# A change to a kernel

A Trainium2 kernel in raw Bass for eight cores. Each change is traced through the code before it is run; then its result is given, and at the end why.

## The inputs

From the reference program:

~~~python
D_MODEL = 2048
BATCH = 4
SEQ = 2048
DEPTH = 1
DEC_BATCH = 128
DEC_SEQ = 4
PAST_LEN = 16384
MIX_WIDTH = D_MODEL
C_CONV = MIX_WIDTH // 2
C_POOL = MIX_WIDTH - C_CONV
CONV_HEADS = 8
CONV_HEAD_DIM = C_CONV // CONV_HEADS
CONV_WIDTH = 31
POOL_WINDOWS = (2, 4, 8, 16)
N_POOL_GROUPS = len(POOL_WINDOWS)
POOL_GROUP = C_POOL // N_POOL_GROUPS
MAX_WINDOW = max(POOL_WINDOWS)
D_FF = 4 * D_MODEL
N_META = 16
EPS = 1e-6
def setup_inputs(seed: int = 0) -> dict:
    key = jax.random.key(seed)
    ks = jax.random.split(key, 20)
    f32 = jnp.float32
    n = lambda k, s, sc: jax.random.normal(k, s, f32) * sc
    return {
        "x_prompt": n(ks[0], (BATCH, SEQ, D_MODEL), 1.0),
        "x_sample": n(ks[1], (DEC_BATCH, DEC_SEQ, D_MODEL), 1.0),
        "state_conv": n(ks[2], (DEPTH, DEC_BATCH, CONV_WIDTH - 1, C_CONV), 0.5),
        "state_pool": n(ks[3], (DEPTH, DEC_BATCH, MAX_WINDOW - 1, C_POOL), 1.0),
        "meta_tokens": n(ks[4], (N_META, D_MODEL), 1.0),
        "norm_mix_g": 1.0 + n(ks[5], (DEPTH, D_MODEL), 0.02),
        "w_in": n(ks[6], (DEPTH, D_MODEL, 2 * C_CONV + C_POOL), D_MODEL ** -0.5),
        "w_dw": n(ks[7], (DEPTH, CONV_WIDTH, C_CONV), CONV_WIDTH ** -0.5),
        "b_dw": n(ks[8], (DEPTH, C_CONV), 0.02),
        "conv_ln_g": 1.0 + n(ks[9], (DEPTH, C_CONV), 0.02),
        "conv_ln_b": n(ks[10], (DEPTH, C_CONV), 0.02),
        "w_pool": n(ks[11], (DEPTH, N_POOL_GROUPS, POOL_GROUP, POOL_GROUP), POOL_GROUP ** -0.5),
        "pool_scale": 1.0 + n(ks[12], (DEPTH, C_POOL), 0.1),
        "w_out": n(ks[13], (DEPTH, C_CONV + C_POOL, D_MODEL), (C_CONV + C_POOL) ** -0.5),
        "norm_ffn_g": 1.0 + n(ks[14], (DEPTH, D_MODEL), 0.02),
        "w_up": n(ks[15], (DEPTH, D_MODEL, D_FF), D_MODEL ** -0.5),
        "w_down": n(ks[16], (DEPTH, D_FF, D_MODEL), D_FF ** -0.5),
        "final_norm_g": 1.0 + n(ks[17], (D_MODEL,), 0.02),
    }
~~~

## The kernel

This version passes the check below. Parts that the changes do not touch are left out, as marked.

~~~python
import contextlib
import numpy as np
import concourse.bass as bass
import concourse.mybir as mybir
from concourse.bass_utils import run_bass_kernel_spmd
F32 = mybir.dt.float32
BF16 = mybir.dt.bfloat16
AF = mybir.ActivationFunctionType
ALU = mybir.AluOpType
D = 2048
NPR = 1024
NH = 30
NS = 64
NSEQ = 16
PC = NH + NPR
NCOL = PC + NS
NTOK = NPR + NS
CC = 1024
DFF = 8192
EPS = 1e-6
WINDOWS = (2, 4, 8, 16)
UW = 1608
RW = 1600
XW = PC + NSEQ * 19
NR = 9
ARENA_BYTES = 212800
def bc(ap, dims):
    return bass.AP(ap.tensor, ap.offset, [list(ap.ap[0])] + [list(d) for d in dims])
TB = [(0, 512), (512, 512), (1024, 94)]
TBK = [(0, 512), (512, 512), (1024, 64)]
NG, GF = 4, 16
CA, CB0, CC0 = (448, 640), (0, 320), (320, 128)
PASS_A = [(960, 128), (448, 512)]
ROWS_C = [(0, 4), (4, 4), (8, 4), (12, 3), (15, 1)]
NLATE = 7
def up_blocks(g, f):
    return (1, 2, 0) if (g, f) == (NG - 1, GF - 1) else (0, 1, 2)
FIRST = [("g", 0), ("a", 0), ("g", 1), ("a", 1), ("g", 2)]
MAIN = [("x", 7), ("x", 6), ("cv", 0), ("g", 3), ("ln", 0), ("a", 3), ("cv", 1), ("x", 5), ("ln", 1), ("g", 4),
# ... lines 40 to 42 left out
CHUNKS = FIRST + [("a", 2)] + [it for it in MAIN if it[0] in "gax"]
MIXED = [("a", 2, 0), ("g", 0, 2), ("a", 2, 1), ("a", 0, 2), ("g", 1, 2), ("a", 1, 2), ("g", 2, 2), ("a", 2, 2)]
ROW = {"a": 0, "g": CC, "x": 2 * CC}
GATE_ORDER = [(j, tb) for tb in range(3) for j in range(3)] + [(j, tb) for j in range(3, 8) for tb in range(3)]
def build():
    nc = bass.Bass("TRN2", target_bir_lowering=False)
    dr = lambda n, s, k="ExternalInput": nc.dram_tensor(n, s, F32, kind=k).ap()
    xs0_d = dr("xs0", [8, 128, 1024])
    xs1_d = dr("xs1", [8, 128, 1024])
    xs2_d = dr("xs2", [128, 16 * 94])
    xr_d = dr("xr", [4, 128, 4 * NTOK])
    win_d = dr("w_in", [24, 128, D])
    wout_d = dr("w_out", [16, 128, D])
# ... lines 56 to 61 left out
    i32_d = dr("i32", [128, 32])
    uch_d = dr("uch", [8, 128, NSEQ * 34])
    xph_d = dr("xph", [8, 128, NSEQ * 19])
    sc_d = dr("sc", [NSEQ, 30, CC])
    sp_d = dr("sp", [NSEQ, 15, CC])
    y_d = dr("y", [128, 16, NTOK], "ExternalOutput")
    uo_d = dr("uo", [128, 8 * 94], "ExternalOutput")
    xo_d = dr("xo", [128, 8 * 94], "ExternalOutput")
    nch_d = dr("nch", [NSEQ, 26, CC], "ExternalOutput")
    nph_d = dr("nph", [NSEQ, 11, CC], "ExternalOutput")
    with contextlib.ExitStack() as st:
        arena = st.enter_context(nc.sbuf_tensor("arena", [128, ARENA_BYTES // 4], F32))
        psum = st.enter_context(nc.psum_tensor("psum", [128, 8, 512], F32))
        sem = lambda n: st.enter_context(nc.semaphore(n))
        def view(off, dtype, nelem):
            nb = nelem * (4 if dtype == F32 else 2)
            assert off % 4 == 0 and nb % 4 == 0 and off + nb <= ARENA_BYTES, (off, nb)
            v = arena[:, off // 4:(off + nb) // 4]
            return v if dtype == F32 else v.bitcast(dtype)
        cur = [0]
        def alloc(nbytes):
            o = cur[0]
            cur[0] += (nbytes + 31) // 32 * 32
            return o
# ... lines 86 to 89 left out
        o_xfp = alloc(8 * 94 * 4)
        o_ring = alloc(NR * 4096)
        o_ht = alloc(16 * NCOL * 2)
        o_hc = alloc(16 * NTOK * 2)
        o_p = alloc(32768 + 3 * UW * 2)
        o_z = alloc(8 * NTOK * 4 + 3 * 2048 + NTOK * 4)
        assert cur[0] <= ARENA_BYTES, cur[0]
        o_u = o_p + 32768
        o_c32 = o_z + 4 * RW * 2 + 64
        o_v = o_c32 + 2 * NTOK * 4
        o_cb = o_v + NTOK * 4
        o_wt = o_cb + 2 * NTOK * 2
        o_sig = o_wt + 2 * 2048
        assert o_sig + 2 * NCOL * 4 <= o_z + 8 * NTOK * 4 + 3 * 2048 + NTOK * 4
        onesf = view(o_onesf, F32, 128)
        onesb = view(o_onesb, BF16, 128)
        GV = view(o_gv, F32, 48).rearrange("p (k c) -> p k c", k=3)
        PRM = view(o_prm, F32, 32).rearrange("p (j k) -> p j k", j=8)
        TAP = view(o_tap, F32, 256).rearrange("p (j k) -> p j k", j=8)
        I32 = view(o_i32, F32, 32)
        EPSC = view(o_eps, F32, 1)
        WP = view(o_wp, BF16, 2048).rearrange("p (g k d) -> p g k d", g=4, k=2)
        RSB = view(o_rs, F32, NCOL)
        UFP = view(o_ufp, F32, 752).rearrange("p (j t) -> p j t", j=8)
        XFP = view(o_xfp, F32, 752).rearrange("p (j t) -> p j t", j=8)
        RING = [view(o_ring + s * 4096, BF16, D) for s in range(NR)]
        W16 = [r.rearrange("p (c e) -> p c e", c=16) for r in RING]
        WL = [view(o_ht + i * 4096, BF16, D) for i in range(NLATE)]
        WL16 = [r.rearrange("p (c e) -> p c e", c=16) for r in WL]
        HT = view(o_ht, BF16, 16 * NCOL).rearrange("p (c t) -> p c t", c=16)
        H2T = view(o_ht, BF16, 16 * NTOK).rearrange("p (c t) -> p c t", c=16)
        HC = view(o_hc, BF16, 16 * NTOK).rearrange("p (c t) -> p c t", c=16)
        AT = view(o_hc, BF16, 16 * NTOK).rearrange("p (c t) -> p c t", c=16)
        XS0 = view(o_hc, F32, 16 * 512).rearrange("p (c t) -> p c t", c=16)
        XS1 = view(o_p, F32, 16 * 512).rearrange("p (c t) -> p c t", c=16)
        XS2 = view(o_z, F32, 16 * 94).rearrange("p (c t) -> p c t", c=16)
        SQA = [view(o_z + 6016 + s * 2048, F32, 512) for s in range(4)]
        SQ2 = view(o_z + 6016 + 8192, F32, 16 * 94)
        ACCA = view(o_z + 6016 + 8192 + 6016, F32, NCOL)
        XB = [view(o_p + s * XW * 4, F32, XW) for s in range(2)]
        SAB = [view(o_p + (2 + s) * XW * 4, F32, XW) for s in range(2)]
        PD = [view(o_p + 4 * XW * 4 + s * XW * 2, BF16, XW) for s in range(4)]
        U = [view(o_u + s * UW * 2, BF16, UW) for s in range(3)]
        R = [view(o_z + q * RW * 2, BF16, RW) for q in range(4)]
        C32 = [view(o_c32 + s * NTOK * 4, F32, NTOK) for s in range(2)]
        V = view(o_v, F32, NTOK)
        CB = view(o_cb, BF16, NTOK)
        CSQ = view(o_cb + NTOK * 2, BF16, NTOK)
        WT = [view(o_wt + s * 2048, BF16, 1024).rearrange("p (q k m) -> p q k m", q=4, k=8) for s in range(2)]
        SIG = [view(o_sig + s * NCOL * 4, F32, NCOL) for s in range(2)]
        X1 = [view(o_p + d * NTOK * 4, F32, NTOK) for d in range(8)] + [view(o_z + d * NTOK * 4, F32, NTOK) for d in range(8)]
        X1Q = [view(o_p, F32, 4 * NTOK), view(o_p + 16 * NTOK, F32, 4 * NTOK), view(o_z, F32, 4 * NTOK), view(o_z + 16 * NTOK, F32, 4 * NTOK)]
        RR = [view(o_z + 8 * NTOK * 4 + s * 2048, F32, 512) for s in range(3)]
        SQL = [view(o_z + 8 * NTOK * 4 + s * 2560, F32, 640) for s in range(2)]
        ACC = view(o_z + 8 * NTOK * 4 + 3 * 2048, F32, NTOK)
        ACC4 = ACC[:, 512:1024]
        def bank(b, n=512):
            return psum[:, b, 0:n]
        units, RANK = {}, {}
        reader_of, count = [], {"act": 0, "dve": 0}
        def unit(name, engine):
            units[name] = len(reader_of)
            count[engine] += 1
            reader_of.append((engine, count[engine]))
            RANK[name] = count[engine]
        for kind, j in FIRST[:2]:
            unit((kind, j, 0), "dve")
        unit(("ss", 0, 0), "act")
        for kind, j in FIRST[2:]:
            unit((kind, j, 0), "dve")
        for kind, j in FIRST:
# ... lines 161 to 165 left out
        for kind, j in MAIN:
            for tb in range(3):
                if kind in "gax":
                    unit((kind, j, tb), "dve")
                if kind == "cv":
                    unit((kind, j, tb), "act")
                if kind == "ln":
# ... lines 173 to 177 left out
        WO_ORDER = [(d, tb) for d in range(14) for tb in range(3)] + [(d, tb) for tb in range(3) for d in (14, 15)]
        for d, tb in WO_ORDER:
            unit(("wo", d, tb), "dve")
        for g in range(NG):
            for f in range(GF):
                for tb in up_blocks(g, f):
                    if g == 0 and f == 0:
                        unit(("ss", 1, tb), "act")
                    unit(("up", g, f, tb), "dve")
# ... lines 187 to 201 left out
        unit(("ss", 2, 3), "act")
        def done(name):
            return units[name] + 1
        LAST = [done((kind, j, 2)) for kind, j in CHUNKS]
        LAST += [done(("wo", d, 2)) for d in range(16)]
        for g in range(NG):
            LAST += [done(("up", g, f, up_blocks(g, f)[2])) for f in range(GF)]
            if g < NG - 1:
                LAST += [done(("dn", g, d, 2)) for d in range(16)]
        BLK_WO, BLK_UP = 24, 40
        GI = {jt: n + 1 for n, jt in enumerate(GATE_ORDER)}
        RSI = {}
        for k in range(3):
            for tb in range(3):
                RSI[(k, tb)] = 3 * k + tb + 1
        RSI[(2, 1)], RSI[(2, 2)], RSI[(2, 0)], RSI[(2, 3)] = 7, 8, 9, 10
        s_unit = sem("unit_done")
        s_read = {"act": sem("act_read_bank"), "dve": sem("dve_read_bank")}
        s_w = [sem("w_in%d" % i) for i in range(NR)]
        s_wl = [sem("w_late_in%d" % i) for i in range(NLATE)]
        s_x0 = [sem("x0_in%d" % i) for i in range(8)]
        s_x1 = [sem("x1_in%d" % i) for i in range(8)]
        s_x2 = sem("x2_in")
        s_gv, s_par, s_wp = sem("gv_in"), sem("par_in"), sem("wp_in")
        s_hist = [sem("hist_in%d" % i) for i in range(3)]
        s_xh = [sem("xhist_in%d" % i) for i in range(2)]
        s_xr = [sem("xr_in%d" % i) for i in range(7)]
        s_r = sem("r_in")
        s_const = sem("const_ready")
        s_sq, s_acc = sem("square"), sem("sum_step")
        s_hta, s_htd = sem("ht_act"), sem("ht_dve")
        s_ln0, s_rs = sem("ln_of_ss"), sem("rs_ready")
        s_sig, s_sgr = sem("sigmoid"), sem("sig_rs")
        s_u, s_xb, s_pstep, s_pool = sem("u_done"), sem("xb_done"), sem("pool_step"), sem("pool_done")
        s_wt, s_cb, s_m2 = sem("wt_ready"), sem("cb_ready"), sem("mu_sq")
        s_lv, s_rstd, s_z, s_sg, s_ct = sem("ln_v"), sem("rstd"), sem("z_ready"), sem("silu_gate"), sem("ct_ready")
        s_h2, s_at = sem("h2_ready"), sem("at_done")
        s_y, s_out, s_copy = sem("y_ready"), sem("y_out"), sem("hist_out")
        s_yg = sem("y_times_g")
        def sync_program():
            eng = nc.sync
            eng.dma_start(out=GV, in_=gv_d.rearrange("p (k c) -> p k c", k=3)).then_inc(s_gv, 16)
            for i in range(8):
# ... lines 245 to 247 left out
            for i in range(8):
                eng.dma_start(out=XS1[:, 2 * i:2 * i + 2, :], in_=xs1_d[i].rearrange("p (c t) -> p c t", c=2)).then_inc(s_x1[i], 16)
            eng.dma_start(out=PRM, in_=prm_d.rearrange("p (j k) -> p j k", j=8)).then_inc(s_par, 16)
            eng.dma_start(out=TAP, in_=tap_d.rearrange("p (j k) -> p j k", j=8)).then_inc(s_par, 16)
            eng.dma_start(out=I32, in_=i32_d).then_inc(s_par, 16)
            def load_xhist(k):
                if k == 0:
                    eng.wait_ge(s_acc, 34)
                    eng.wait_ge(s_hta, 16)
                if k >= 2:
                    eng.wait_ge(s_pool, k - 1)
                eng.dma_start(out=XB[k % 2][:, PC:XW], in_=xph_d[7 - k]).then_inc(s_xh[k % 2], 16)
            def load_r(j):
                eng.wait_ge(s_read["dve"], max(RANK[("a", j, tb)] for tb in range(3)))
                eng.wait_ge(s_u, j + 1)
                if j >= 1:
                    eng.wait_ge(s_unit, done(("cv", j - 1, 2)))
                for q in range(4):
                    eng.dma_start(out=R[q], in_=bc(U[j % 3][32 * q:32 * q + 32, :], [[2, 4], [1, RW]])).then_inc(s_r, 16)
            load_xhist(0)
            load_xhist(1)
            load_r(0)
            for kind, j in MAIN:
                if kind == "cv" and j < 7:
                    load_r(j + 1)
                if kind == "x" and 7 - j + 1 >= 2 and j > 0:
                    load_xhist(7 - j + 1)
            eng.wait_ge(s_pool, 8)
            for d in range(4):
                eng.dma_start(out=X1[d], in_=xr_d[0, :, NTOK * d:NTOK * d + NTOK]).then_inc(s_xr[d], 16)
            eng.wait_ge(s_unit, done(("pm", 0, 1, 2)))
            eng.wait_ge(s_r, 64 * 8)
            eng.dma_start(out=X1Q[1], in_=xr_d[1]).then_inc(s_xr[4], 16)
            eng.wait_ge(s_ct, 8)
            eng.dma_start(out=X1Q[2], in_=xr_d[2]).then_inc(s_xr[5], 16)
            eng.dma_start(out=X1Q[3], in_=xr_d[3]).then_inc(s_xr[6], 16)
            eng.wait_ge(s_unit, done(("wo", 15, 2)))
            eng.dma_start(out=uo_d, in_=UFP.rearrange("p j t -> p (j t)")).then_inc(s_out, 16)
            eng.dma_start(out=xo_d, in_=XFP.rearrange("p j t -> p (j t)")).then_inc(s_out, 16)
            eng.dma_start(out=nch_d, in_=sc_d[:, 4:30, :]).then_inc(s_copy, 16)
            eng.dma_start(out=nph_d, in_=sp_d[:, 4:15, :]).then_inc(s_copy, 16)
            n_out = 2
            for k, (c0, n) in enumerate((CA, CB0)):
                for d in range(0, 16, 2):
                    eng.wait_ge(s_y, 16 * k + d + 2)
                    src = X1Q[d // 4].rearrange("p (d t) -> p d t", d=4)[:, d % 4:d % 4 + 2, c0:c0 + n]
                    eng.dma_start(out=y_d[:, d:d + 2, c0:c0 + n], in_=src).then_inc(s_out, 16)
# ... lines 295 to 303 left out
        def gpsimd_program():
            eng = nc.gpsimd
            def load_w(b):
                if b < BLK_WO:
                    kind, j = CHUNKS[b]
                    src = win_d[b]
                elif b < BLK_UP:
                    src = wout_d[b - BLK_WO]
                else:
                    g, i = divmod(b - BLK_UP, 32)
                    src = wup_d[16 * g + i] if i < 16 else wdn_d[16 * g + i - 16]
                if b >= NR:
                    eng.wait_ge(s_unit, LAST[b - NR])
                eng.dma_start(out=RING[b % NR], in_=src).then_inc(s_w[b % NR], 16)
            def load_hist(j):
                if j >= 3:
                    eng.wait_ge(s_r, 64 * (j - 2))
                eng.dma_start(out=U[j % 3][:, PC:PC + NSEQ * 34], in_=uch_d[j]).then_inc(s_hist[j % 3], 16)
            def sig_times_rs(j, tb):
                c0, n = TB[tb]
                eng.wait_ge(s_sig, GI[(j, tb)])
                eng.tensor_tensor(out=SIG[j % 2][:, c0:c0 + n], in0=SIG[j % 2][:, c0:c0 + n], in1=RSB[:, c0:c0 + n], op=ALU.mult
                                  ).then_inc(s_sgr, 1)
            load_w(0)
            eng.memset(onesf, 1.0).then_inc(s_const, 1)
            eng.memset(onesb, 1.0 / 128.0).then_inc(s_const, 1)
            eng.memset(EPSC, EPS).then_inc(s_const, 1)
            for s in range(3):
                eng.memset(U[s][:, PC + NSEQ * 34:UW], 0.0).then_inc(s_const, 1)
            eng.wait_ge(s_x0[4], 16)
            load_w(1)
            eng.wait_ge(s_x0[7], 16)
            for b in range(2, 5):
                load_w(b)
            for j, tb in GATE_ORDER[:2]:
                sig_times_rs(j, tb)
            eng.wait_ge(s_x1[4], 16)
            load_w(5)
            eng.wait_ge(s_x1[7], 16)
            load_w(6)
            for j in range(3):
                load_hist(j)
            load_w(7)
            load_w(8)
            eng.dma_start(out=WP, in_=wpool_d.rearrange("p (g k d) -> p g k d", g=4, k=2)).then_inc(s_wp, 16)
            for j, tb in GATE_ORDER[2:9]:
                sig_times_rs(j, tb)
            eng.wait_ge(s_r, 64)
            for n in range(6):
                load_w(NR + n)
            n = 6
            for kind, j in MAIN:
                if kind == "g":
                    for tb in range(3):
                        sig_times_rs(j, tb)
                if kind in "gax":
                    load_w(NR + n)
                    n += 1
                if kind == "cv" and j + 3 < 8:
                    load_hist(j + 3)
            for b in range(NR + n, 168 - NLATE):
                load_w(b)
            eng.wait_ge(s_unit, done(("up", NG - 1, GF - 1, 0)))
            for i in range(NLATE):
                eng.dma_start(out=WL[i], in_=wdn_d[64 - NLATE + i]).then_inc(s_wl[i], 16)
        def tensor_program():
            eng = nc.tensor
            def begin(name):
                n = units[name]
                if n >= 8:
                    engine, rank = reader_of[n - 8]
                    eng.wait_ge(s_read[engine], rank)
                return n % 8
            def weights(b):
                eng.wait_ge(s_w[b % NR], 16 * (b // NR + 1))
                return b % NR
            def proj(name, slot, tb):
                c0, n = TB[tb]
                b = begin(name)
                for c in range(16):
                    ins = eng.matmul(bank(b, n), W16[slot][:, c, :], HT[:, c, c0:c0 + n], start=(c == 0), stop=(c == 15))
                ins.then_inc(s_unit, 1)
            def sum_squares(k, tb, src, steps):
                c0, n = (TBK if k else TB)[tb]
                b = begin(("ss", k, tb))
                eng.wait_ge(s_acc, steps)
                eng.matmul(bank(b, n), onesf, src[:, c0:c0 + n], start=True, stop=True).then_inc(s_unit, 1)
            eng.wait_ge(s_const, 6)
            slot = weights(0)
            b = begin((FIRST[0][0], FIRST[0][1], 0))
            for c in range(16):
                if c % 2 == 0:
                    eng.wait_ge(s_hta, c // 2 + 1)
                else:
                    eng.wait_ge(s_htd, c // 2 + 1)
                ins = eng.matmul(bank(b), W16[slot][:, c, :], HT[:, c, 0:512], start=(c == 0), stop=(c == 15))
            ins.then_inc(s_unit, 1)
            for n in range(1, 5):
                kind, j = FIRST[n]
# ... lines 403 to 405 left out
            for c in range(16):
                if c % 2 == 0:
                    eng.wait_ge(s_hta, 8 + c // 2 + 1)
                else:
                    eng.wait_ge(s_htd, 9 + c // 2 + 1)
                for n in range(5):
                    kind, j = FIRST[n]
                    b = begin((kind, j, 1)) if c == 0 else units[(kind, j, 1)] % 8
                    ins = eng.matmul(bank(b), W16[n][:, c, :], HT[:, c, 512:1024], start=(c == 0), stop=(c == 15))
                    if c == 15:
                        ins.then_inc(s_unit, 1)
            sum_squares(0, 1, ACCA, 34)
            sum_squares(0, 2, ACCA, 34)
            slot = weights(5)
            for name in MIXED:
                proj(name, CHUNKS.index(name[:2]), name[2])
            def conv(j):
                eng.wait_ge(s_wt, j + 1)
                eng.wait_ge(s_r, 64 * (j + 1))
                for tb, (c0, n) in enumerate(TBK):
                    b = begin(("cv", j, tb))
                    for k in range(8):
                        o = c0 + 8 * (k // 2) + k % 2
                        for q in range(4):
                            dst = psum[32 * q:32 * q + 32, b, 0:n]
                            if tb < 2:
                                rhs = R[q][:, o:o + n]
                            else:
                                dst = dst.rearrange("p (s t) -> p s t", s=NSEQ)
                                rhs = bc(R[q][:, PC - 1024 + o:], [[34, NSEQ], [1, 4]])
                            ins = eng.matmul(dst, WT[j % 2][:, q, k, :], rhs, start=(k == 0), stop=(k == 7))
                    ins.then_inc(s_unit, 1)
            def layer_norm(j):
                eng.wait_ge(s_cb, 6 * j + 6)
                for tb, (c0, n) in enumerate(TBK):
                    b = begin(("mu", j, tb))
                    eng.matmul(bank(b, n), onesb, CB[:, c0:c0 + n], start=True, stop=True).then_inc(s_unit, 1)
                    b = begin(("e2", j, tb))
                    eng.matmul(bank(b, n), onesb, CSQ[:, c0:c0 + n], start=True, stop=True).then_inc(s_unit, 1)
            def pool_mm(gi):
                eng.wait_ge(s_wp, 16)
                eng.wait_ge(s_pool, 8 - 2 * gi)
                for tb, (c0, n) in enumerate(TBK):
                    for oc in range(2):
                        b = begin(("pm", gi, oc, tb))
                        for kc in range(2):
                            src = PD[(7 - 2 * gi - kc) % 4]
                            if tb < 2:
                                out, rhs = bank(b, n), src[:, NH + c0:NH + c0 + n]
                            else:
                                out = bank(b, n).rearrange("p (s t) -> p s t", s=NSEQ)
                                rhs = bc(src[:, PC + 15:], [[19, NSEQ], [1, 4]])
                            ins = eng.matmul(out, WP[:, gi, kc, oc * 128:(oc + 1) * 128], rhs, start=(kc == 0), stop=(kc == 1))
                        ins.then_inc(s_unit, 1)
            def out_part(d, tb, slot, chunks, first, last):
                c0, n = TBK[tb]
                b = begin(("wo", d, tb)) if first else units[("wo", d, tb)] % 8
                for c in chunks:
                    ins = eng.matmul(bank(b, n), W16[slot][:, c, :], HC[:, c, c0:c0 + n], start=(first and c == chunks[0]),
                                     stop=(last and c == chunks[-1]))
                if last:
                    ins.then_inc(s_unit, 1)
            most = [0, 1, 2, 3, 4, 5, 6] + list(range(10, 16))
            n = 6
            for kind, j in MAIN:
                if kind in "gax":
                    slot = weights(n)
                    n += 1
                    for tb in range(3):
                        proj((kind, j, tb), slot, tb)
                if kind == "cv":
                    conv(j)
                if kind == "ln":
                    layer_norm(j)
                if kind == "pm" and j > 0:
                    pool_mm(j)
            eng.wait_ge(s_ct, 7)
# ... lines 483 to 485 left out
            pool_mm(0)
            out_part(0, 2, BLK_WO % NR, most, True, False)
            for tb in range(3):
                out_part(1, tb, weights(BLK_WO + 1), most, True, False)
            eng.wait_ge(s_ct, 8)
            eng.wait_ge(s_read["act"], RANK[("pm", 0, 1, 2)])
            for d in range(2):
                for tb in range(3):
                    out_part(d, tb, (BLK_WO + d) % NR, [7, 8, 9], False, True)
            for d, tb in WO_ORDER[6:]:
                out_part(d, tb, weights(BLK_WO + d) if tb == 0 else (BLK_WO + d) % NR, list(range(16)), True, True)
            for g in range(NG):
                for f in range(GF):
                    slot = weights(BLK_UP + 32 * g + f)
                    for tb in up_blocks(g, f):
                        c0, n = TBK[tb]
                        if g == 0 and f == 0:
                            sum_squares(1, tb, ACC, ACC_STEP[(1, 15, tb)])
                            eng.wait_ge(s_h2, WO_ORDER.index((15, tb)) + 1)
                        b = begin(("up", g, f, tb))
                        for c in range(16):
                            ins = eng.matmul(bank(b, n), W16[slot][:, c, :], H2T[:, c, c0:c0 + n], start=(c == 0), stop=(c == 15))
                        ins.then_inc(s_unit, 1)
                if g < NG - 1:
                    for d in range(16):
                        slot = weights(BLK_UP + 32 * g + 16 + d)
                        for tb, (c0, n) in enumerate(TBK):
# ... lines 513 to 515 left out
                            for f in range(16):
                                ins = eng.matmul(bank(b, n), W16[slot][:, f, :], AT[:, f, c0:c0 + n], start=(f == 0), stop=(f == 15))
                            ins.then_inc(s_unit, 1)
            def last_block(d):
                i = d - (16 - NLATE)
                if i < 0:
                    return W16[weights(BLK_UP + 32 * (NG - 1) + 16 + d)]
                eng.wait_ge(s_wl[i], 16)
                return WL16[i]
            def last_down(out, wd, c0, n):
                for f in range(16):
                    ins = eng.matmul(out, wd[:, f, :], AT[:, f, c0:c0 + n], start=(f == 0), stop=(f == 15))
                return ins
            def last_squares(k, c0, n, steps):
                b = begin(("ss", 2, k))
                eng.wait_ge(s_acc, steps)
                eng.matmul(bank(b, n), onesf, ACC[:, c0:c0 + n], start=True, stop=True).then_inc(s_unit, 1)
            for d in range(16):
                wd = last_block(d)
                for k, (c0, n) in enumerate(PASS_A):
                    if d == 0:
                        eng.wait_ge(s_at, 48 * NG - 1 + k)
                    b = begin(("da", d, k))
                    last_down(bank(b, n), wd, c0, n).then_inc(s_unit, 1)
            for d in range(16):
                wd = last_block(d)
                c0, n = CB0
                b = begin(("db", d))
                last_down(bank(b, n), wd, c0, n).then_inc(s_unit, 1)
                if d == 1:
                    for k in range(2):
                        last_squares(1 + k, *PASS_A[k], ACC_A)
            c0, n = CC0
            def rows_c(q):
                d0, nd = ROWS_C[q]
                b = begin(("dc", q))
                for i in range(nd):
                    ins = last_down(bank(b)[:, n * i:n * i + n], last_block(d0 + i), c0, n)
                    if q == 0 and i == 2:
                        last_squares(0, *CB0, ACC_B)
                ins.then_inc(s_unit, 1)
            for q in range(4):
                rows_c(q)
            b = begin(("ss", 2, 3))
            eng.wait_ge(s_acc, ACC_C)
            for i in range(4):
                eng.matmul(bank(b, n), onesf, ACC4[:, n * i:n * i + n], start=(i == 0), stop=False)
            rows_c(4)
            eng.wait_ge(s_sq, SQ_LAST[("c", 3)])
            for i in range(3):
                eng.matmul(bank(b, n), onesf, SQL[1][:, n * i:n * i + n], start=False, stop=False)
            eng.wait_ge(s_sq, SQ_LAST[("c", 4)])
            eng.matmul(bank(b, n), onesf, SQL[0][:, 0:n], start=False, stop=True).then_inc(s_unit, 1)
        ACC_STEP, SQ_STEP = {}, {}
        na, ns = 34, 33
        for d, tb in WO_ORDER:
            ns += 1
            SQ_STEP[(1, d, tb)] = ns
            if d > 0:
                na += 1
            ACC_STEP[(1, d, tb)] = na
        SQ_LAST, ACC_LAST = {}, {}
        for k, rows, added in (("a", 16, 16), ("b", 16, 16), ("c", 5, 3)):
# ... lines 579 to 584 left out
        ACC_A, ACC_B, ACC_C = ACC_LAST[("a", 15)], ACC_LAST[("b", 15)], ACC_LAST[("c", 2)]
        def scalar_program():
            eng = nc.scalar
            def got(name):
                eng.wait_ge(s_unit, done(name))
                return units[name] % 8
            def rsqrt_row(k, tb):
                c0, n = (TBK if k else TB)[tb]
                i = RSI[(k, tb)]
                b = got(("ss", k, tb))
                eng.activation(out=RSB[:, c0:c0 + n], in_=bank(b, n), func=AF.Ln, scale=1.0 / D, bias=EPSC).then_inc(s_read["act"], 1)
                eng.wait_ge(s_read["act"], RANK[("ss", k, tb)])
                eng.activation(out=RSB[:, c0:c0 + n], in_=RSB[:, c0:c0 + n], func=AF.Exp, scale=-0.5).then_inc(s_rs, 1)
            def prepare(tb, src, s_in, base):
                for c in range(16):
# ... lines 600 to 603 left out
                    if c == 0:
                        dst = ACCA[:, 512 * tb:512 * tb + 512]
                    else:
                        dst = SQA[c % 4]
                        if c >= 5:
                            eng.wait_ge(s_acc, (0 if tb == 0 else 19) + c - 4)
                        elif tb == 1:
                            eng.wait_ge(s_acc, 15)
                    eng.activation(out=dst, in_=src[:, c, :], func=AF.Square).then_inc(s_sq, 1)
            def sigmoid(j, tb):
                c0, n = TB[tb]
                eng.wait_ge(s_read["dve"], RANK[("g", j, tb)])
                eng.activation(out=SIG[j % 2][:, c0:c0 + n], in_=SIG[j % 2][:, c0:c0 + n], func=AF.Sigmoid).then_inc(s_sig, 1)
            tables = lambda name: eng.preload_act_table_set(name)
            LOGEXP, SIGM = "natural_log_exp_and_others", "sigmoid_and_others"
# ... lines 619 to 638 left out
            def conv_out(j):
                bias = PRM[:, j, 0:1]
                if j >= 2:
                    eng.wait_ge(s_ct, j - 1)
                if j >= 1:
                    eng.wait_ge(s_unit, done(("e2", j - 1, 2)))
                for tb, (c0, n) in enumerate(TBK):
                    b = got(("cv", j, tb))
                    eng.activation(out=CB[:, c0:c0 + n], in_=bank(b, n), func=AF.Identity, bias=bias).then_inc(s_cb, 1)
                    eng.activation(out=CSQ[:, c0:c0 + n], in_=bank(b, n), func=AF.Square, bias=bias).then_inc(s_cb, 1)
                    eng.activation(out=C32[j % 2][:, c0:c0 + n], in_=bank(b, n), func=AF.Identity, bias=bias
                                   ).then_inc(s_read["act"], 1)
            def norm_stats(j):
                if j >= 1:
                    eng.wait_ge(s_ct, j)
                for tb, (c0, n) in enumerate(TBK):
                    b = got(("mu", j, tb))
                    eng.activation(out=V[:, c0:c0 + n], in_=bank(b, n), func=AF.Square).then_inc(s_m2, 1)
                tables(LOGEXP)
                eng.wait_ge(s_read["dve"], RANK[("e2", j, 2)])
                eng.activation(out=V, in_=V, func=AF.Ln, bias=EPSC).then_inc(s_lv, 1)
                eng.wait_ge(s_lv, j + 1)
                eng.activation(out=V, in_=V, func=AF.Exp, scale=-0.5).then_inc(s_rstd, 1)
                tables(SIGM)
            def silu_gate(j):
                eng.wait_ge(s_z, j + 1)
                eng.activation(out=V, in_=C32[j % 2], func=AF.Sigmoid, bias=PRM[:, j, 2:3]).then_inc(s_sg, 1)
# ... lines 666 to 688 left out
            def square(k, d, tb):
                c0, n = TBK[tb]
                i = SQ_STEP[(k, d, tb)]
                if d == 0:
                    dst = ACC[:, c0:c0 + n]
                else:
                    dst = RR[i % 3][:, 0:n]
                    if i > 36:
                        eng.wait_ge(s_acc, ACC_BEFORE[i - 3])
                eng.activation(out=dst, in_=X1[d][:, c0:c0 + n], func=AF.Square).then_inc(s_sq, 1)
            ACC_BEFORE = {i: ACC_STEP[key] for key, i in SQ_STEP.items()}
# ... lines 700 to 705 left out
            for g in range(NG):
                for f in range(GF):
                    for i, tb in enumerate(up_blocks(g, f)):
                        c0, n = TBK[tb]
                        k = 48 * g + 3 * f + i
                        if g == 0 and f == 0:
                            rsqrt_row(1, tb)
                        eng.wait_ge(s_read["dve"], RANK[("up", g, f, tb)])
                        eng.activation(out=AT[:, f, c0:c0 + n], in_=RR[k % 3][:, 0:n], func=AF.Square).then_inc(s_at, 1)
            def last_rsqrt(k, c0, n):
                b = got(("ss", 2, k))
                eng.activation(out=RSB[:, c0:c0 + n], in_=bank(b, n), func=AF.Ln, scale=1.0 / D, bias=EPSC).then_inc(s_read["act"], 1)
                eng.wait_ge(s_read["act"], RANK[("ss", 2, k)])
                eng.activation(out=RSB[:, c0:c0 + n], in_=RSB[:, c0:c0 + n], func=AF.Exp, scale=-0.5).then_inc(s_rs, 1)
            def last_square(k, i, src, dst):
                if i >= 3:
                    eng.wait_ge(s_acc, ACC_LAST[(k, i - 2)])
                eng.activation(out=dst, in_=src, func=AF.Square).then_inc(s_sq, 1)
            eng.wait_ge(s_at, 192)
            for d in range(16):
                c0, n = CA
                eng.wait_ge(s_read["dve"], RANK[("da", d, 1)])
                last_square("a", d, X1[d][:, c0:c0 + n], SQL[d % 2] if d else ACC[:, c0:c0 + n])
            eng.wait_ge(s_acc, ACC_A)
            for d in range(16):
                c0, n = CB0
                eng.wait_ge(s_read["dve"], RANK[("db", d)])
                last_square("b", d, X1[d][:, c0:c0 + n], SQL[d % 2][:, 0:n] if d else ACC[:, c0:c0 + n])
                if d == 1:
                    for k in range(2):
# ... lines 736 to 738 left out
            def times_g(d0, nd):
                for d in range(d0, d0 + nd):
                    eng.activation(out=X1[d][:, c0:c0 + n], in_=X1[d][:, c0:c0 + n], func=AF.Identity, scale=GV[:, 2, d:d + 1]
                                   ).then_inc(s_yg, 1)
            for q, (d0, nd) in enumerate(ROWS_C):
                eng.wait_ge(s_read["dve"], RANK[("dc", q)])
                src = X1Q[d0 // 4].rearrange("p (d t) -> p d t", d=4)[:, d0 % 4:d0 % 4 + nd, c0:c0 + n]
                dst = SQL[q % 2][:, 0:n * nd] if q else ACC4
                last_square("c", q, src, dst.rearrange("p (d t) -> p d t", d=nd))
                if q == 0:
# ... lines 749 to 755 left out
        def vector_program():
            eng = nc.vector
            def got(name):
                eng.wait_ge(s_unit, done(name))
                return units[name] % 8
            acc_n = [0]
            def add_square(dst, src, i):
                eng.wait_ge(s_sq, i)
                if acc_n[0]:
                    eng.wait_ge(s_acc, acc_n[0])
                eng.tensor_tensor(out=dst, in0=dst, in1=src, op=ALU.add).then_inc(s_acc, 1)
                acc_n[0] += 1
            def prepare(tb, src, s_in, base):
                for c in range(16):
                    if tb == 1 and c == 8:
                        gate(2, 0)
                    if c % 2 == 1:
                        eng.wait_ge(s_in[c // 2], 16)
                        eng.tensor_scalar(out=HT[:, c, 512 * tb:512 * tb + 512], in0=src[:, c, :], scalar1=GV[:, 0, c:c + 1],
                                          scalar2=None, op0=ALU.mult).then_inc(s_htd, 1)
                    if c >= 1:
                        add_square(ACCA[:, 512 * tb:512 * tb + 512], SQA[c % 4], base + c + 1)
            def prepare_last():
                eng.wait_ge(s_x2, 16)
                eng.tensor_tensor(out=HT[:, :, 1024:NCOL], in0=XS2, in1=bc(GV[:, 0, :], [[1, 16], [0, 94]]), op=ALU.mult
                                  ).then_inc(s_htd, 1)
                for h in (8, 4, 2, 1):
                    eng.wait_ge(s_sq, 17)
                    eng.wait_ge(s_acc, acc_n[0])
                    dst = SQ2[:, 0:94 * h] if h > 1 else ACCA[:, 1024:NCOL]
                    eng.tensor_tensor(out=dst, in0=SQ2[:, 0:94 * h], in1=SQ2[:, 94 * h:188 * h], op=ALU.add).then_inc(s_acc, 1)
                    acc_n[0] += 1
            def gate(j, tb):
                c0, n = TB[tb]
                b = got(("g", j, tb))
                eng.wait_ge(s_rs, RSI[(0, tb)])
                if j >= 2:
                    eng.wait_ge(s_read["dve"], RANK[("a", j - 2, tb)])
                eng.tensor_tensor(out=SIG[j % 2][:, c0:c0 + n], in0=bank(b, n), in1=RSB[:, c0:c0 + n], op=ALU.mult
                                  ).then_inc(s_read["dve"], 1)
            def glu(j, tb):
                c0, n = TB[tb]
                b = got(("a", j, tb))
                eng.wait_ge(s_sgr, GI[(j, tb)])
                if j >= 3:
                    eng.wait_ge(s_r, 64 * (j - 2))
                if tb < 2:
                    eng.tensor_tensor(out=U[j % 3][:, c0:c0 + n], in0=bank(b, n), in1=SIG[j % 2][:, c0:c0 + n], op=ALU.mult
                                      ).then_inc(s_read["dve"], 1)
                else:
                    eng.tensor_tensor(out=UFP[:, j, :], in0=bank(b, 94), in1=SIG[j % 2][:, 1024:NCOL], op=ALU.mult
                                      ).then_inc(s_read["dve"], 1)
                    eng.wait_ge(s_read["dve"], RANK[("a", j, 2)])
                    eng.tensor_copy(U[j % 3][:, 1024:PC], UFP[:, j, 0:30])
                    eng.wait_ge(s_hist[j % 3], 16 * (j // 3 + 1))
                    eng.tensor_copy(bc(U[j % 3][:, PC + 30:], [[34, NSEQ], [1, 4]]),
                                    UFP[:, j, 30:94].rearrange("p (s t) -> p s t", s=NSEQ)).then_inc(s_u, 1)
            def pool_in(j, tb):
                c0, n = TB[tb]
                k = 7 - j
                b = got(("x", j, tb))
                if k >= 2:
                    eng.wait_ge(s_pool, k - 1)
                if tb < 2:
                    eng.tensor_tensor(out=XB[k % 2][:, c0:c0 + n], in0=bank(b, n), in1=RSB[:, c0:c0 + n], op=ALU.mult
                                      ).then_inc(s_read["dve"], 1)
                else:
                    eng.tensor_tensor(out=XFP[:, j, :], in0=bank(b, 94), in1=RSB[:, 1024:NCOL], op=ALU.mult
                                      ).then_inc(s_read["dve"], 1)
                    eng.wait_ge(s_read["dve"], RANK[("x", j, 2)])
                    eng.tensor_copy(XB[k % 2][:, 1024:PC], XFP[:, j, 0:30])
                    eng.wait_ge(s_xh[k % 2], 16 * (k // 2 + 1))
                    eng.tensor_copy(bc(XB[k % 2][:, PC + 15:], [[19, NSEQ], [1, 4]]),
                                    XFP[:, j, 30:94].rearrange("p (s t) -> p s t", s=NSEQ)).then_inc(s_xb, 1)
            pstep = [0]
            def pooling(j):
# ... lines 832 to 847 left out
                if k >= 4:
                    eng.wait_ge(s_unit, done(("pm", (11 - k) // 2, 1, 2)))
                eng.scalar_tensor_tensor(out=PD[k % 4][:, NH:XW], in0=src[:, NH:XW], scalar=1.0 / w, in1=X[:, NH:XW],
                                         op0=ALU.mult, op1=ALU.subtract).then_inc(s_pool, 1)
            def taps(j):
                if j >= 2:
                    eng.wait_ge(s_unit, done(("cv", j - 2, 2)))
                eng.tensor_tensor(out=WT[j % 2].rearrange("p q k m -> p (q k) m"), in0=bc(I32, [[0, 32], [1, 32]]),
                                  in1=bc(TAP[:, j, :], [[1, 32], [0, 32]]), op=ALU.mult).then_inc(s_wt, 1)
            def centre(j):
                for tb, (c0, n) in enumerate(TBK):
                    be = got(("e2", j, tb))
                    bm = units[("mu", j, tb)] % 8
                    eng.wait_ge(s_m2, 3 * j + tb + 1)
                    eng.wait_ge(s_read["act"], RANK[("cv", j, tb)])
                    eng.tensor_tensor(out=C32[j % 2][:, c0:c0 + n], in0=C32[j % 2][:, c0:c0 + n], in1=bank(bm, n), op=ALU.subtract
                                      ).then_inc(s_read["dve"], 1)
                    eng.tensor_tensor(out=V[:, c0:c0 + n], in0=bank(be, n), in1=V[:, c0:c0 + n], op=ALU.subtract
                                      ).then_inc(s_read["dve"], 1)
            def normalise(j):
                eng.wait_ge(s_rstd, j + 1)
                eng.wait_ge(s_read["dve"], RANK[("e2", j, 2)])
                eng.scalar_tensor_tensor(out=C32[j % 2], in0=C32[j % 2], scalar=PRM[:, j, 1:2], in1=V, op0=ALU.mult, op1=ALU.mult
                                         ).then_inc(s_z, 1)
            def silu(j):
                eng.wait_ge(s_sg, j + 1)
                eng.scalar_tensor_tensor(out=HC[:, j, :], in0=C32[j % 2], scalar=PRM[:, j, 2:3], in1=V, op0=ALU.add, op1=ALU.mult
                                         ).then_inc(s_ct, 1)
# ... lines 876 to 886 left out
            for kind, j, tb in MIXED:
                if kind == "g":
                    gate(j, tb)
                else:
                    glu(j, tb)
            eng.wait_ge(s_par, 48)
# ... lines 893 to 913 left out
            def mix_add(name, d, tb):
                c0, n = TBK[tb]
                b = got(name)
                eng.tensor_tensor(out=X1[d][:, c0:c0 + n], in0=bank(b, n), in1=X1[d][:, c0:c0 + n], op=ALU.add
                                  ).then_inc(s_read["dve"], 1)
            def take_square(k, d, tb):
                c0, n = TBK[tb]
                if d > 0:
                    i = SQ_STEP[(k, d, tb)]
                    add_square(ACC[:, c0:c0 + n], RR[i % 3][:, 0:n], i)
            for n, (d, tb) in enumerate(WO_ORDER):
                eng.wait_ge(s_xr[d if d < 4 else 3 + d // 4], 16)
                mix_add(("wo", d, tb), d, tb)
                if n >= 1:
                    take_square(1, *WO_ORDER[n - 1])
            take_square(1, *WO_ORDER[-1])
            for g in range(NG):
# ... lines 931 to 942 left out
                if g < NG - 1:
                    for d in range(16):
                        for tb in range(3):
                            eng.wait_ge(s_read["dve"], RANK[("dn", g - 1, d, tb) if g else ("wo", d, tb)])
                            mix_add(("dn", g, d, tb), d, tb)
            def last_add(name, d, c0, n):
                b = got(name)
                eng.tensor_tensor(out=X1[d][:, c0:c0 + n], in0=bank(b, n), in1=X1[d][:, c0:c0 + n], op=ALU.add
                                  ).then_inc(s_read["dve"], 1)
            def scale_out(d, c0, n, rs, name):
                eng.wait_ge(s_rs, rs)
                eng.wait_ge(s_sq, SQ_LAST[name])
                eng.scalar_tensor_tensor(out=X1[d][:, c0:c0 + n], in0=X1[d][:, c0:c0 + n], scalar=GV[:, 2, d:d + 1],
                                         in1=RSB[:, c0:c0 + n], op0=ALU.mult, op1=ALU.mult).then_inc(s_y, 1)
# ... lines 957 to 987 left out
            for q in range(4):
                x = X1Q[q].rearrange("p (d t) -> p d t", d=4)[:, :, c0:c0 + n]
                eng.wait_ge(s_rs, RSI[(2, 3)])
                eng.wait_ge(s_yg, 4 * q + 4)
                eng.tensor_tensor(out=x, in0=x, in1=bc(RSB[:, c0:c0 + n], [[0, 4], [1, n]]), op=ALU.mult).then_inc(s_y, 1)
        sync_program()
        gpsimd_program()
# ... lines 995 to 998 left out
_NC_CACHE = {}
# ... lines 1000 to 1067 left out
~~~

## The check

Each version is built for the chip and then run in the instruction-level simulator with its race detector on. The run must end, and the outputs must be finite and agree with the reference within bounds. A version can fail by a data race, a semaphore race, a deadlock, NaN or inf, wrong values, a read of memory that it has not written, or a refusal by the build. The simulator fills memory that was never written with NaN and refuses most reads of bytes that still belong to an earlier tile.

## Change 1, to the kernel above

~~~diff
--- before.py
+++ after.py
@@ -130,7 +130,12 @@
         SAB = [view(o_p + (2 + s) * XW * 4, F32, XW) for s in range(2)]
         PD = [view(o_p + 4 * XW * 4 + s * XW * 2, BF16, XW) for s in range(4)]
         U = [view(o_u + s * UW * 2, BF16, UW) for s in range(3)]
-        R = [view(o_z + q * RW * 2, BF16, RW) for q in range(4)]
+        R0 = [view(o_z + q * RW * 2, BF16, RW) for q in range(4)]
+        R1 = [view(o_hc + 6 * NTOK * 2 + q * RW * 2, BF16, RW) for q in range(4)]
+        RBUF = [R1 if j in (1, 3, 5) else R0 for j in range(8)]
+        RPREV = (None, None, 0, 1, 2, 3, 4, 6)
+        RSEM = [int(j in (1, 3, 5)) for j in range(8)]
+        RNUM = (1, 1, 2, 2, 3, 3, 4, 5)
         C32 = [view(o_c32 + s * NTOK * 4, F32, NTOK) for s in range(2)]
         V = view(o_v, F32, NTOK)
         CB = view(o_cb, BF16, NTOK)
@@ -226,7 +231,7 @@
         s_hist = [sem("hist_in%d" % i) for i in range(3)]
         s_xh = [sem("xhist_in%d" % i) for i in range(2)]
         s_xr = [sem("xr_in%d" % i) for i in range(7)]
-        s_r = sem("r_in")
+        s_r = [sem("r_in%d" % i) for i in range(2)]
         s_const = sem("const_ready")
         s_sq, s_acc = sem("square"), sem("sum_step")
         s_hta, s_htd = sem("ht_act"), sem("ht_dve")
@@ -260,23 +265,25 @@
             def load_r(j):
                 eng.wait_ge(s_read["dve"], max(RANK[("a", j, tb)] for tb in range(3)))
                 eng.wait_ge(s_u, j + 1)
-                if j >= 1:
-                    eng.wait_ge(s_unit, done(("cv", j - 1, 2)))
+                if RPREV[j] is not None:
+                    eng.wait_ge(s_unit, done(("cv", RPREV[j], 2)))
                 for q in range(4):
-                    eng.dma_start(out=R[q], in_=bc(U[j % 3][32 * q:32 * q + 32, :], [[2, 4], [1, RW]])).then_inc(s_r, 16)
+                    eng.dma_start(out=RBUF[j][q], in_=bc(U[j % 3][32 * q:32 * q + 32, :], [[2, 4], [1, RW]])).then_inc(s_r[RSEM[j]], 16)
             load_xhist(0)
             load_xhist(1)
             load_r(0)
+            load_r(1)
+            load_r(2)
             for kind, j in MAIN:
-                if kind == "cv" and j < 7:
-                    load_r(j + 1)
+                if kind == "a":
+                    load_r(j)
                 if kind == "x" and 7 - j + 1 >= 2 and j > 0:
                     load_xhist(7 - j + 1)
             eng.wait_ge(s_pool, 8)
             for d in range(4):
                 eng.dma_start(out=X1[d], in_=xr_d[0, :, NTOK * d:NTOK * d + NTOK]).then_inc(s_xr[d], 16)
             eng.wait_ge(s_unit, done(("pm", 0, 1, 2)))
-            eng.wait_ge(s_r, 64 * 8)
+            eng.wait_ge(s_r[RSEM[7]], 64 * RNUM[7])
             eng.dma_start(out=X1Q[1], in_=xr_d[1]).then_inc(s_xr[4], 16)
             eng.wait_ge(s_ct, 8)
             eng.dma_start(out=X1Q[2], in_=xr_d[2]).then_inc(s_xr[5], 16)
@@ -317,7 +324,7 @@
                 eng.dma_start(out=RING[b % NR], in_=src).then_inc(s_w[b % NR], 16)
             def load_hist(j):
                 if j >= 3:
-                    eng.wait_ge(s_r, 64 * (j - 2))
+                    eng.wait_ge(s_r[RSEM[j - 3]], 64 * RNUM[j - 3])
                 eng.dma_start(out=U[j % 3][:, PC:PC + NSEQ * 34], in_=uch_d[j]).then_inc(s_hist[j % 3], 16)
             def sig_times_rs(j, tb):
                 c0, n = TB[tb]
@@ -348,10 +355,8 @@
             eng.dma_start(out=WP, in_=wpool_d.rearrange("p (g k d) -> p g k d", g=4, k=2)).then_inc(s_wp, 16)
             for j, tb in GATE_ORDER[2:9]:
                 sig_times_rs(j, tb)
-            eng.wait_ge(s_r, 64)
-            for n in range(6):
-                load_w(NR + n)
-            n = 6
+            eng.wait_ge(s_r[0], 64)
+            n = 0
             for kind, j in MAIN:
                 if kind == "g":
                     for tb in range(3):
@@ -421,7 +426,7 @@
                 proj(name, CHUNKS.index(name[:2]), name[2])
             def conv(j):
                 eng.wait_ge(s_wt, j + 1)
-                eng.wait_ge(s_r, 64 * (j + 1))
+                eng.wait_ge(s_r[RSEM[j]], 64 * RNUM[j])
                 for tb, (c0, n) in enumerate(TBK):
                     b = begin(("cv", j, tb))
                     for k in range(8):
@@ -429,10 +434,10 @@
                         for q in range(4):
                             dst = psum[32 * q:32 * q + 32, b, 0:n]
                             if tb < 2:
-                                rhs = R[q][:, o:o + n]
+                                rhs = RBUF[j][q][:, o:o + n]
                             else:
                                 dst = dst.rearrange("p (s t) -> p s t", s=NSEQ)
-                                rhs = bc(R[q][:, PC - 1024 + o:], [[34, NSEQ], [1, 4]])
+                                rhs = bc(RBUF[j][q][:, PC - 1024 + o:], [[34, NSEQ], [1, 4]])
                             ins = eng.matmul(dst, WT[j % 2][:, q, k, :], rhs, start=(k == 0), stop=(k == 7))
                     ins.then_inc(s_unit, 1)
             def layer_norm(j):
@@ -551,16 +556,16 @@
                 b = begin(("dc", q))
                 for i in range(nd):
                     ins = last_down(bank(b)[:, n * i:n * i + n], last_block(d0 + i), c0, n)
-                    if q == 0 and i == 2:
+                    if q == 0 and i == 1:
                         last_squares(0, *CB0, ACC_B)
                 ins.then_inc(s_unit, 1)
             for q in range(4):
                 rows_c(q)
+            rows_c(4)
             b = begin(("ss", 2, 3))
             eng.wait_ge(s_acc, ACC_C)
             for i in range(4):
                 eng.matmul(bank(b, n), onesf, ACC4[:, n * i:n * i + n], start=(i == 0), stop=False)
-            rows_c(4)
             eng.wait_ge(s_sq, SQ_LAST[("c", 3)])
             for i in range(3):
                 eng.matmul(bank(b, n), onesf, SQL[1][:, n * i:n * i + n], start=False, stop=False)
@@ -798,7 +803,7 @@
                 b = got(("a", j, tb))
                 eng.wait_ge(s_sgr, GI[(j, tb)])
                 if j >= 3:
-                    eng.wait_ge(s_r, 64 * (j - 2))
+                    eng.wait_ge(s_r[RSEM[j - 3]], 64 * RNUM[j - 3])
                 if tb < 2:
                     eng.tensor_tensor(out=U[j % 3][:, c0:c0 + n], in0=bank(b, n), in1=SIG[j % 2][:, c0:c0 + n], op=ALU.mult
                                       ).then_inc(s_read["dve"], 1)
~~~

### Trace

1. The hunks, in order.
 - Views: `R` becomes `R0` at `o_z` and `R1` at `o_hc + 6 * NTOK * 2`. `RBUF`, `RPREV`, `RSEM` and `RNUM` are new tables.
 - Semaphores: `s_r` becomes two.
 - Sync queue: `load_r` uses the tables. `load_r(1)` and `load_r(2)` move ahead of MAIN, and the others are issued at the "a" items instead of at "cv". The later wait becomes `s_r[RSEM[7]]`.
 - gpsimd: `load_hist` uses the tables. The block of six early `load_w` calls is removed, with `n = 0` instead of 6.
 - PE: `conv` uses the tables. In the last phase `last_squares(0, ...)` moves from i == 2 to i == 1, and `rows_c(4)` moves ahead of `begin(("ss", 2, 3))`.
 - DVE: `glu` waits through the tables.

2. Tables. `R1` serves j = 1, 3, 5 and `R0` serves 0, 2, 4, 6, 7.
 - Semaphore 0 takes loads 0, 2, 4, 6, 7, so counts 1, 2, 3, 4, 5. `RNUM` at those places is 1, 2, 3, 4, 5.
 - Semaphore 1 takes 1, 3, 5, so counts 1, 2, 3. `RNUM` there is 1, 2, 3.
 - Previous user of the buffer: 2←0, 3←1, 4←2, 5←3, 6←4, 7←6. `RPREV` is `(None, None, 0, 1, 2, 3, 4, 6)`, the same.

3. Can a wait on `s_r` be met by the wrong load? Each load adds 4 × 16 = 64. Load 2 is issued after `done(("cv", 0, 2))`, and conv(0) itself waited for `s_r[0]` at 64. Load 7 follows cv 6, which waited for 256. Load 5 follows cv 3, which waited for 128 on semaphore 1. The Trainium skill warns that two DMAs in flight sharing a semaphore can fill one another's count. Here two loads of one semaphore never overlap, and each wait asks for the full count. Splitting by parity is what allows loads 0 and 1 to be in flight together.

4. Bytes of `R1`. A chunk of `HC` is 1088 × 2 = 2176 bytes. `R1` starts at 13056, the start of chunk 6, and takes 4 × 3200 = 12800 bytes, ending at 25856, inside chunk 11 (23936 to 26112). It lies within the 34816 bytes at `o_hc`, so no space is added. Earlier tenant: `XS0`, 32768 bytes. Next tenants: `HC` chunks 6 to 11.

5. Is `XS0` dead when load 1 writes `R1`? `load_r(1)` waits for the DVE reads of ("a", 1, *) and for `s_u` >= 2. DVE's own reads of `XS0` in `prepare` come earlier in its stream, and the PE waited on `s_htd` for them. ScalarE's reads raised `s_sq` and `s_hta`. `add_square` waits on the first and the PE on the second before the units that glu(1) consumes. All reads are therefore ordered before the DMA.

6. Are the `HC` writes after the last use of `R1`, conv(5)? Chunk 6 is written by `silu(6)`, which waits on `s_sg`. That comes from ScalarE after the layer norm of block 6, hence after conv(6) and, on the in-order PE, after conv(5). Chunk 7 is later still. Chunks 8 and 9 match pool group 0, and `pool_mm(0)` is issued after MAIN.
   Chunks 10 and 11 belong to group 1, as `most` with `range(10, 16)` suggests. Their ScalarE write waits for pm 1, so it is safe exactly when cv 5 precedes ("pm", 1) in MAIN. MAIN is partly left out. pool_mm(1) needs `s_pool` >= 6, hence x 2 pooled, which puts it late. Returning j = 7 to `R0` agrees with a boundary placed after cv 5. Nothing printed contradicts the order.

7. `R0` for j = 0 has the same bytes and waits as before. `U[j % 3]` reuse: glu(j) waits for load j − 3 by its own semaphore and count; j = 4 waits `s_r[1]` >= 64 and j = 7 waits `s_r[0]` >= 192. `load_hist` uses the same pairs, so nothing overwrites a `U` still being copied.

8. Sync order: can a load wait for something behind it on the same queue? Start: xhist 0, xhist 1, r 0, r 1, r 2. Load 2 waits for cv 0. MAIN begins x 7, x 6, cv 0, and both x items need only xhist 0 and 1, already issued. Then x 6 issues xhist 2 after `s_pool` >= 1. Then a 3 issues load 3, which waits for cv 1, the next PE item after a 3. Then x 5 issues xhist 3. No cycle in the printed part.

9. The hardest trip is `load_r(7)`, issued at ("a", 7) but waiting for cv 6, while load_r(3) to load_r(6) wait only for cv j − 2. An xhist load behind it is held until cv 6 finishes. If x 1 follows a 7, xhist 7 is held; with two such x items before cv 6 there could be a cycle through `pool_in`, if the PE needs a bank that DVE reads only after it. The printed start has one x after each cv (cv 1, x 5). Carried on, that gives x 1 after cv 5 and x 0 after cv 6, which does not close a cycle. The rest of MAIN is not printed, so this remains a risk without evidence of failure.

10. gpsimd. Before, blocks 9 to 14 were loaded early and MAIN loaded from 15. Now the m-th "gax" item loads block 9 + m, while the PE's m-th item uses 6 + m, so the lead is three blocks. Blocks 6, 7, 8 are preloaded for x 7, x 6, g 3; a 3 uses 9, issued at x 7. MAIN has 18 such items, so n ends at 18 and `range(NR + n, 168 - NLATE)` starts at 27. The set 9 to 160 is loaded once each in order. `load_w(9 + m)` waits `LAST[m]`, a chunk the PE has passed by its item m. In between, `load_hist(j + 3)` at cv j waits for load j, which conv(j) needs too and which depends only on earlier PE items. `sig_times_rs` needs a gate whose weights were loaded three items before. No cycle.

11. Sync tail. `X1Q[1]` covers `o_p` + 17408 to 34816, which includes the first 2048 bytes of `U[0]`, read by loads 0, 3, 6. The wait at 320 on semaphore 0 covers 0 and 6. Load 3 is on semaphore 1, but load 5 waited for cv 3, and the preceding wait on pm (0, 1, 2) follows it on the PE. That closes it.

12. `last_squares(0, ...)` one matmul group earlier: it waits for `ACC_B`, which comes from the "db" units, all issued before. Its unit increment still precedes that of dc 0, so numbers match. Its bank differs from dc 0's, so `start` does not clear the open row bank.

13. `rows_c(4)` before `begin(("ss", 2, 3))`: dc 4 raised `s_unit` before ss (2, 3) in both versions. dc 4 does not need `ACC_C`. The square for q = 4 writes `SQL[0]` and waits `ACC_LAST[("c", 2)]` itself, so the earlier row cannot overwrite q = 2's squares. The sum then reads `ACC4`, `SQL[1]` and `SQL[0]` behind their waits. The accumulation into the ss bank now runs without an interposed unit.

14. Weighing. Counts, previous users and byte ranges agree. The riskiest new access is the DMA into `R1` over `HC` chunks 6 to 11; for its first use the wait on `s_u` and the DVE reads closes it, and for chunk 6 the chain through `s_sg` does. What stays open is the unprinted MAIN: cv 5 against pm 1, and x 0 against cv 6. The forecast is a pass, with a sync-queue deadlock or a race on chunks 10 and 11 as the remaining possibilities.

Verdict before the run: it passes the check (chance of passing: 75 in 100).

### Result

The version passed the check. It also gave the right result on a Trainium2 chip.

## Why change 1 passed

A near version failed with a semaphore race:

~~~text
SemaphoreRace: Pool (I-234) waits for semaphore $151 r_in >= 64, which can be met by SP (I-71) (incremented it to 16), SP (I-72) (incremented it to 32), SP (I-73) (incremented it to 48), SP (I-74) (incremented it to 64) and also by SP (I-77) (incremented it to 80), SP (I-78) (incremented it to 96), SP (I-79) (incremented it to 112), SP (I-80) (incremented it to 128): on hardware the wait may pass after either.
~~~

From that version to this one (the hunks that bear on the fault; 2 others are left out):

~~~diff
--- before.py
+++ after.py
@@ -135,4 +135,6 @@
         RBUF = [R1 if j in (1, 3, 5) else R0 for j in range(8)]
         RPREV = (None, None, 0, 1, 2, 3, 4, 6)
+        RSEM = [int(j in (1, 3, 5)) for j in range(8)]
+        RNUM = (1, 1, 2, 2, 3, 3, 4, 5)
         C32 = [view(o_c32 + s * NTOK * 4, F32, NTOK) for s in range(2)]
         V = view(o_v, F32, NTOK)
@@ -230,5 +232,5 @@
         s_xh = [sem("xhist_in%d" % i) for i in range(2)]
         s_xr = [sem("xr_in%d" % i) for i in range(7)]
-        s_r = sem("r_in")
+        s_r = [sem("r_in%d" % i) for i in range(2)]
         s_const = sem("const_ready")
         s_sq, s_acc = sem("square"), sem("sum_step")
@@ -267,5 +269,5 @@
                     eng.wait_ge(s_unit, done(("cv", RPREV[j], 2)))
                 for q in range(4):
-                    eng.dma_start(out=RBUF[j][q], in_=bc(U[j % 3][32 * q:32 * q + 32, :], [[2, 4], [1, RW]])).then_inc(s_r, 16)
+                    eng.dma_start(out=RBUF[j][q], in_=bc(U[j % 3][32 * q:32 * q + 32, :], [[2, 4], [1, RW]])).then_inc(s_r[RSEM[j]], 16)
             load_xhist(0)
             load_xhist(1)
@@ -323,5 +325,5 @@
             def load_hist(j):
                 if j >= 3:
-                    eng.wait_ge(s_r, 64 * (j - 2))
+                    eng.wait_ge(s_r[RSEM[j - 3]], 64 * RNUM[j - 3])
                 eng.dma_start(out=U[j % 3][:, PC:PC + NSEQ * 34], in_=uch_d[j]).then_inc(s_hist[j % 3], 16)
             def sig_times_rs(j, tb):
@@ -354,5 +356,5 @@
             for j, tb in GATE_ORDER[2:9]:
                 sig_times_rs(j, tb)
-            eng.wait_ge(s_r, 64)
+            eng.wait_ge(s_r[0], 64)
             n = 0
             for kind, j in MAIN:
@@ -425,5 +427,5 @@
             def conv(j):
                 eng.wait_ge(s_wt, j + 1)
-                eng.wait_ge(s_r, 64 * (j + 1))
+                eng.wait_ge(s_r[RSEM[j]], 64 * RNUM[j])
                 for tb, (c0, n) in enumerate(TBK):
                     b = begin(("cv", j, tb))
~~~

The easiest place to break is the early issue of `load_r(0)`, `load_r(1)` and `load_r(2)`. Load 1 writes `R1` and has `RPREV[1]` of `None`, so no wait orders it after load 0. Each load adds 4 × 16 = 64.

The near version counted both on one `s_r`. Its message shows a Pool wait at 64 that SP I-71 to I-74 can meet with 16 to 64, and also SP I-77 to I-80, listed at 80 to 128. Load 1 could stand in for load 0. The Pool line is likely `eng.wait_ge(s_r, 64)` ahead of MAIN; `load_hist(3)` waited at the same value.

Here `then_inc(s_r[RSEM[j]], 16)` sends loads 1, 3 and 5 to the second semaphore, and Pool waits on `s_r[0]`. The next load on `s_r[0]` is load 2, held by `done(("cv", 0, 2))`, and `conv(0)` itself waits `s_r[0]` at 64. No other load can fill that count.

The message names the fault, and the DMA skill page gives the rule: one semaphore per in-flight slot. The original kernel kept one `s_r` safe because load j + 1 waited for `cv` j. This version passed on the chip too; no chip result of the near version is shown.

The trace in hindsight. The forecast was right. Step 3 decided it: loads sharing a semaphore never overlap, and loads 0 and 1 may fly together only because their semaphores differ. One phrase there is false: "Splitting by parity". `RSEM` is 1 for 1, 3 and 5 only; load 7 is odd and counts on semaphore 0, as step 2 says. These counts recompute: 13056 + 12800 = 25856, 18 load items in MAIN, 64 × 5 = 320.

Steps 6 and 9 rested on the left-out part of MAIN, step 9 by extending a pattern. That pattern, one x after each cv, is misread: the printed items after cv 0 are g 3, ln 0, a 3 and cv 1, with no x among them, so cv 1 with x 5 is its only printed case. The pass settles both doubts for the simulated run: no race on chunks 10 and 11, no cycle around `load_r(7)`. Step 5 leaned on a partly left-out `prepare`.

To carry over. When a change lets two DMA loads be in flight that were serial before, check for every wait on their semaphore whether the other load's increments could supply the count. Give each in-flight slot its own semaphore, and show that the next load on it is ordered after the previous load's full count, or after every wait for that count.
